# A change to a kernel

A Trainium2 kernel in Tile. Each change is traced through the code before it is run; then its result is given, and at the end why.

## The inputs

From the reference program:

~~~python
D_MODEL = 2048
BATCH = 1
SEQ = 256
DEPTH = 2
N_MEM = 256
GRID_W = 64
HEAD_DIM = 128
MIX_WIDTH = D_MODEL
MEM_HEADS = 4
MEM_WIDTH = MEM_HEADS * HEAD_DIM
TOK_WIDTH = MIX_WIDTH - MEM_WIDTH
CHUNK = 128
A_GROUPS = TOK_WIDTH // HEAD_DIM
A_GROUP_DIM = HEAD_DIM
Q_HEADS = TOK_WIDTH // HEAD_DIM
KV_HEADS = 4
Q_PER_KV = Q_HEADS // KV_HEADS
KV_WIDTH = KV_HEADS * HEAD_DIM
Q_BLOCK = 128
ROPE_THETA = 10000.0
ROPE_PAIRS = HEAD_DIM // 4
D_FF = ((8 * D_MODEL // 3 + 255) // 256) * 256
N_MIXERS = 2
N_A = (DEPTH + 1) // 2
N_B = DEPTH // 2
EPS = 1e-6
kernel_name = "hybrid_gmlp_axial_gqa_memory_encoder"
_drawn_inputs = setup_inputs
def setup_inputs(seed: int = 0) -> dict:
    key = jax.random.key(seed)
    ks = jax.random.split(key, 20)
    f32 = jnp.float32
    def nrm(k, shape, fan_in):
        return jax.random.normal(k, shape, f32) * (fan_in ** -0.5)
    def gain(k, shape):
        return 1.0 + 0.02 * jax.random.normal(k, shape, f32)
    return {
        "x": jax.random.normal(ks[0], (BATCH, SEQ, D_MODEL), f32),
        "mem": jax.random.normal(ks[1], (BATCH, N_MEM, D_MODEL), f32),
        "g_mix": gain(ks[2], (DEPTH, D_MODEL)),
        "g_ffn": gain(ks[3], (DEPTH, D_MODEL)),
        "w_in_a": nrm(ks[4], (N_A, D_MODEL, 2 * TOK_WIDTH + MEM_WIDTH), D_MODEL),
        "g_v_a": gain(ks[5], (N_A, TOK_WIDTH)),
        "w_spatial": nrm(ks[6], (N_A, A_GROUPS, CHUNK, CHUNK), CHUNK),
        "b_spatial": 0.02 * jax.random.normal(ks[7], (N_A, A_GROUPS, CHUNK), f32),
        "w_in_b": nrm(ks[8], (N_B, D_MODEL, TOK_WIDTH + 2 * KV_WIDTH + MEM_WIDTH), D_MODEL),
        "g_q_b": gain(ks[9], (N_B, HEAD_DIM)),
        "g_k_b": gain(ks[10], (N_B, HEAD_DIM)),
        "g_mem": gain(ks[11], (DEPTH, D_MODEL)),
        "w_mem_kv": nrm(ks[12], (DEPTH, D_MODEL, 2 * MEM_WIDTH), D_MODEL),
        "g_mq": gain(ks[13], (DEPTH, HEAD_DIM)),
        "g_mk": gain(ks[14], (DEPTH, HEAD_DIM)),
        "w_out": nrm(ks[15], (DEPTH, MIX_WIDTH, D_MODEL), MIX_WIDTH),
        "w_gate_up": nrm(ks[16], (DEPTH, D_MODEL, 2 * D_FF), D_MODEL),
        "w_down": nrm(ks[17], (DEPTH, D_FF, D_MODEL), D_FF),
    }
def setup_inputs(seed=0):
    import zlib
    import numpy as np
    out = dict(_drawn_inputs(seed))
    spreads = {}
    factors = {'g_mix': 3.162,
     'g_ffn': 3.025,
     'g_v_a': 4.681,
     'b_spatial': 4.845,
     'g_q_b': 8.0,
     'g_k_b': 8.0,
     'g_mem': 8.0,
     'g_mq': 8.0,
     'g_mk': 8.0}
    for name, (base, spread) in spreads.items():
        noise = np.random.default_rng([zlib.crc32(name.encode()), seed]).standard_normal(out[name].shape)
        drawn = base * np.exp(spread * noise) if base else spread * noise
        out[name] = __import__('jax').numpy.asarray(drawn.astype(out[name].dtype))
    for name, factor in factors.items():
        out[name] = (out[name] * factor).astype(out[name].dtype)
    return out
~~~

## The kernel

This version passes the check below.

~~~python
from contextlib import ExitStack
import numpy as np
import concourse.bass as bass
import concourse.tile as tile
from concourse import mybir
from concourse.masks import make_identity
from concourse._compat import with_exitstack
F32 = mybir.dt.float32
F32R = mybir.dt.float32r
AF = mybir.ActivationFunctionType
ALU = mybir.AluOpType
AX = mybir.AxisListType
P = 128
D = 2048
S = 256
DEPTH = 2
HD = 128
TOK = 1536
MEMW = 512
DFF = 5632
GRID_W = 64
ROPE_THETA = 10000.0
EPS = 1e-6
NB = 512
NT = S // P
KD = D // P
KC2 = 2
KC4 = 4
class Parts:
    def __init__(self):
        self.ap = {}
    def put(self, kc, t, hi, lo):
        self.ap[kc, t] = (hi, lo)
    def get(self, kc, t):
        return self.ap[kc, t]
@with_exitstack
def encoder(ctx: ExitStack, tc: tile.TileContext, x, mem, g_mix, g_ffn, w_in_a, g_v_a, w_spatial, b_spatial,
            w_in_b, g_q_b, g_k_b, g_mem, w_mem_kv, g_mq, g_mk, w_out, w_gate_up, w_down, rope_c, rope_s, out):
    nc = tc.nc
    PS = bass.MemoryType.PSUM
    const = ctx.enter_context(tc.tile_pool(name="const", bufs=1))
    xp = ctx.enter_context(tc.tile_pool(name="xp", bufs=1))
    hp = ctx.enter_context(tc.tile_pool(name="hp", bufs=16))
    ap_ = ctx.enter_context(tc.tile_pool(name="ap", bufs=44))
    wp = ctx.enter_context(tc.tile_pool(name="wp", bufs=4))
    kp = ctx.enter_context(tc.tile_pool(name="kp", bufs=2))
    sp = ctx.enter_context(tc.tile_pool(name="sp", bufs=4))
    dram = ctx.enter_context(tc.tile_pool(name="dram", bufs=1, space=bass.MemoryType.DRAM))
    psa = ctx.enter_context(tc.tile_pool(name="psa", bufs=4, space=PS))
    psm = ctx.enter_context(tc.tile_pool(name="psm", bufs=4, space=PS))
    uid = [0]
    def nm(s):
        uid[0] += 1
        return f"{s}_{uid[0]}"
    def big(dt=F32):
        return ap_.tile([P, NB], dt, tag="a", name=nm("a"))
    def small(n, long=False):
        return sp.tile([P, n], F32, tag=f"{'r' if long else 's'}{n}", name=nm(f"s{n}"), bufs=8 if long else 6)
    def misc():
        return psm.tile([P, NB], F32, tag="m", name=nm("m"))
    def v4(a):
        return a.rearrange("p (c n) -> p c n", n=P)
    def bcast4(col):
        return col.unsqueeze(2).to_broadcast([P, 4, P])
    junk = kp.tile([P, NB], F32, name="junk", bufs=1)
    clock = [0]
    queue = []
    def later(delay, fn):
        queue.append((clock[0] + delay, len(queue), fn))
    def tick():
        clock[0] += 1
        run_due(clock[0])
    def run_due(until):
        while True:
            due = sorted(q for q in queue if q is not None and q[0] <= until)
            if not due:
                return
            queue[due[0][1]] = None
            due[0][2]()
    def flush():
        run_due(1 << 30)
    ident = const.tile([P, P], F32, name="ident")
    make_identity(nc, ident)
    mhalf = const.tile([P, 8], F32, name="mhalf")
    nc.gpsimd.memset(mhalf, -0.5)
    X = [[xp.tile([P, NB], F32, name=f"x_{t}_{j}") for j in range(4)] for t in range(NT)]
    def load_x(t, j):
        nc.sync.dma_start(X[t][j], x[0, t * P:(t + 1) * P, j * NB:(j + 1) * NB])
    gst, gcol = {}, {}
    def load_gain(kind, g):
        gst[kind] = const.tile([32, P], F32, name=f"gst_{kind}")
        nc.scalar.dma_start(gst[kind], g.rearrange("l (c p) -> (l c) p", p=P))
    def gain_columns(kind):
        gcol[kind] = const.tile([P, 32], F32, name=f"gcol_{kind}")
        gps = misc()
        nc.tensor.transpose(gps[:, :32], gst[kind], ident[:32, :32])
        nc.vector.tensor_copy(gcol[kind], gps[:, :32])
    def gslice(kind, l):
        return gcol[kind][:, 16 * l:16 * l + 16]
    load_gain("mix", g_mix)
    nc.scalar.activation(junk[:, :8], mhalf, AF.Square)
    load_x(0, 0)
    gain_columns("mix")
    bst = const.tile([12, P], F32, name="bst")
    bcol = const.tile([P, 12], F32, name="bcol")
    rc = const.tile([P, NT, P], F32, name="rc")
    rs = const.tile([P, NT, P], F32, name="rs")
    ghead = {}
    def load_head_gain(key, src, scale=None):
        t = const.tile([P, P], F32, name=f"gh_{key}")
        nc.scalar.dma_start(t, src.partition_broadcast(P))
        if scale is not None:
            nc.gpsimd.tensor_scalar(t, t, scale, 0.0, ALU.mult, ALU.add)
        ghead[key] = t
    def load_rest_of_constants():
        load_gain("mem", g_mem)
        load_gain("ffn", g_ffn)
        nc.scalar.dma_start(bst, b_spatial[0])
        for l in range(DEPTH):
            load_head_gain(f"mq{l}", g_mq[l], HD ** -0.5)
            load_head_gain(f"mk{l}", g_mk[l])
        load_head_gain("q", g_q_b[0], HD ** -0.5)
        load_head_gain("k", g_k_b[0])
        nc.scalar.dma_start(rc, rope_c.rearrange("(t p) d -> p t d", p=P))
        nc.scalar.dma_start(rs, rope_s.rearrange("(t p) d -> p t d", p=P))
    def columns():
        gain_columns("mem")
        gain_columns("ffn")
        bps = misc()
        nc.tensor.transpose(bps[:, :12], bst, ident[:12, :12])
        nc.vector.tensor_copy(bcol, bps[:, :12])
    def rsqrt_mean(ss, n, width, r=None):
        m = small(n)
        nc.gpsimd.tensor_scalar(m, ss, 1.0 / width, EPS, ALU.mult, ALU.add)
        if r is None:
            r = small(n, long=True)
        nc.gpsimd.tensor_tensor(r, m, mhalf[:, :n], ALU.pow)
        return r
    def split(src, pool, tag, shape):
        hi = pool.tile(shape, F32R, tag=tag, name=nm("hi"))
        lo = pool.tile(shape, F32R, tag=tag, name=nm("lo"))
        nc.scalar.copy(hi, src)
        nc.vector.tensor_tensor(lo, src, hi.bitcast(F32), ALU.subtract)
        return hi, lo
    def matmul3(out, a, b, start, stop):
        nc.tensor.matmul(out, lhsT=a[0], rhs=b[0], start=start, stop=False)
        nc.tensor.matmul(out, lhsT=a[1], rhs=b[0], start=False, stop=False)
        nc.tensor.matmul(out, lhsT=a[0], rhs=b[1], start=False, stop=stop)
    def transpose4(src, dst):
        for c in range(4):
            nc.tensor.transpose(dst[:, c * P:(c + 1) * P], src[:, c * P:(c + 1) * P], ident)
    def square_sum(src, out):
        nc.scalar.activation(junk, src, AF.Square, accum_out=out)
    def norm_piece(src, t, j, g, parts, pool, tag):
        tp = misc()
        transpose4(src, tp)
        gained(tp, t, j, g, parts, pool, tag)
        return tp
    def gained(tp, t, j, g, parts, pool, tag):
        hi = pool.tile([P, 4, P], F32R, tag=tag, name=nm("hi"))
        lo = pool.tile([P, 4, P], F32R, tag=tag, name=nm("lo"))
        for c in range(4):
            gc = g[:, 4 * j + c:4 * j + c + 1]
            nc.scalar.activation(hi[:, c, :], v4(tp)[:, c, :], AF.Copy, scale=gc)
            nc.vector.scalar_tensor_tensor(lo[:, c, :], v4(tp)[:, c, :], gc, hi[:, c, :].bitcast(F32), ALU.mult,
                                           ALU.subtract)
            parts.put(4 * j + c, t, hi[:, c, :], lo[:, c, :])
    class Norm:
        def __init__(self):
            self.ss = [small(4, long=True) for _ in range(NT)]
        def add(self, src, t, j):
            square_sum(src, self.ss[t][:, j:j + 1])
        def finish(self, out=(None, None)):
            self.r = []
            for t in range(NT):
                tot = small(1)
                nc.vector.tensor_reduce(tot, self.ss[t], AX.X, ALU.add)
                self.r.append(rsqrt_mean(tot, 1, D, out[t]))
    class Linear:
        def __init__(self, parts, w, n0, nk=KD):
            self.parts, self.w, self.n0, self.left, self.first, self.raw = parts, w, n0, nk, True, {}
            self.acc = [psa.tile([P, NB], F32, tag="acc", name=nm("acc")) for _ in range(NT)]
        def fetch(self, k0, n):
            raw = wp.tile([P, KC4, NB], F32, tag="raw", name=nm("raw"), bufs=3)
            src = self.w[k0 * P:(k0 + n) * P, self.n0:self.n0 + NB]
            nc.sync.dma_start(raw[:, :n], src.rearrange("(c p) n -> p c n", p=P))
            self.raw[k0] = raw
        def run(self, units):
            for k0, n in units:
                if k0 not in self.raw:
                    self.fetch(k0, n)
                raw = self.raw.pop(k0)
                for s in range(0, n, KC2):
                    m = min(KC2, n - s)
                    rw = raw[:, s:s + m]
                    whi = wp.tile([P, KC2, NB], F32R, tag="whi", name=nm("whi"))[:, :m]
                    wlo = wp.tile([P, KC2, NB], F32R, tag="wlo", name=nm("wlo"), bufs=3)[:, :m]
                    nc.scalar.copy(whi, rw)
                    nc.vector.tensor_tensor(wlo, rw, whi.bitcast(F32), ALU.subtract)
                    self.left -= m
                    for t in range(NT):
                        for c in range(m):
                            matmul3(self.acc[t], self.parts.get(k0 + s + c, t), (whi[:, c, :], wlo[:, c, :]),
                                    self.first and c == 0, self.left == 0 and c == m - 1)
                    self.first = False
                    tick()
            return self.acc
    kd = [(k, KC4) for k in range(0, KD, KC4)]
    def linear(parts, w, n0, units=kd, nk=KD):
        return Linear(parts, w, n0, nk).run(units)
    def head_norm(acc, r, gain, rope=False):
        ss = small(8)
        for t in range(NT):
            for h in range(4):
                hs = slice(h * P, (h + 1) * P)
                nc.scalar.activation(junk[:, hs], acc[t][:, hs], AF.Square, scale=r[t],
                                     accum_out=ss[:, 4 * t + h:4 * t + h + 1])
        rh = rsqrt_mean(ss, 8, HD)
        res = []
        for t in range(NT):
            rr = small(4)
            nc.vector.tensor_scalar(rr, rh[:, 4 * t:4 * t + 4], r[t], None, ALU.mult)
            qn = big()
            for h in range(4):
                hs = slice(h * P, (h + 1) * P)
                nc.vector.scalar_tensor_tensor(qn[:, hs], acc[t][:, hs], rr[:, h:h + 1], gain, ALU.mult, ALU.mult)
            if rope:
                q5 = qn.rearrange("p (n a h e) -> p n a h e", a=2, h=2, e=32)
                t1 = big()
                nc.vector.tensor_tensor(v4(t1), v4(qn), rc[:, t, :].unsqueeze(1).to_broadcast([P, 4, P]), ALU.mult)
                t2 = big()
                t25 = t2.rearrange("p (n a h e) -> p n a h e", a=2, h=2, e=32)
                rs4 = rs[:, t, :].rearrange("p (a h e) -> p a h e", h=2, e=32)
                for h in range(2):
                    nc.vector.tensor_tensor(t25[:, :, :, h, :], q5[:, :, :, 1 - h, :],
                                            rs4[:, :, h, :].unsqueeze(1).to_broadcast([P, 4, 2, 32]), ALU.mult)
                nc.vector.tensor_tensor(t1, t1, t2, ALU.add)
                qn = t1
            res.append(qn)
        return res
    def heads_T(qn):
        hi = [ap_.tile([P, 2, S], F32R, tag="a", name=nm("hi")) for _ in range(2)]
        lo = [ap_.tile([P, 2, S], F32R, tag="a", name=nm("lo")) for _ in range(2)]
        for t in range(NT):
            ts = slice(t * P, (t + 1) * P)
            tp = misc()
            transpose4(qn[t], tp)
            for pr in range(2):
                src = v4(tp)[:, 2 * pr:2 * pr + 2, :]
                nc.scalar.copy(hi[pr][:, :, ts], src)
                nc.vector.tensor_tensor(lo[pr][:, :, ts], src, hi[pr][:, :, ts].bitcast(F32), ALU.subtract)
        return hi, lo
    def attend(qn, waits, keys, values, kv_of, kc0, parts):
        st = {}
        def head(p, h):
            return p[0][h // 2][:, h % 2, :], p[1][h // 2][:, h % 2, :]
        def queries():
            st["qT"] = heads_T(qn)
        def scores(pr):
            for h in (2 * pr, 2 * pr + 1):
                kp_ = head(keys(), kv_of(h))
                qp_ = head(st["qT"], h)
                sc = misc()
                for t in range(NT):
                    ts = slice(t * P, (t + 1) * P)
                    matmul3(sc[:, t * S:(t + 1) * S], (qp_[0][:, ts], qp_[1][:, ts]), kp_, True, True)
                nmx = small(2)
                nc.vector.tensor_reduce(nmx, sc.rearrange("p (t k) -> p t k", t=NT), AX.X, ALU.max, negate=True)
                pe = big()
                sm = small(2)
                for t in range(NT):
                    nc.scalar.activation(pe[:, t * S:(t + 1) * S], sc[:, t * S:(t + 1) * S], AF.Exp,
                                         bias=nmx[:, t:t + 1], accum_out=sm[:, t:t + 1])
                rcp = small(2)
                nc.vector.reciprocal(rcp, sm)
                for t in range(NT):
                    nc.vector.tensor_scalar(pe[:, t * S:(t + 1) * S], pe[:, t * S:(t + 1) * S], rcp[:, t:t + 1], None,
                                            ALU.mult)
                st["p", h] = pe
        def turn(pr):
            for h in (2 * pr, 2 * pr + 1):
                pn = st["p", h]
                pt = misc()
                for t in range(NT):
                    for kc in range(2):
                        nc.tensor.transpose(pt[:, kc * S + t * P:kc * S + (t + 1) * P],
                                            pn[:, t * S + kc * P:t * S + (kc + 1) * P], ident)
                st["t", h] = split(pt, ap_, "a", [P, NB])
        def weigh(pr):
            V = values()
            po = misc()
            for hh in range(2):
                h = 2 * pr + hh
                kv = kv_of(h)
                phi, plo = st["t", h]
                for kc in range(2):
                    vhi, vlo = V[kc]
                    vs, ks = slice(kv * P, (kv + 1) * P), slice(kc * S, (kc + 1) * S)
                    matmul3(po[:, hh * S:(hh + 1) * S], (vhi[:, vs], vlo[:, vs]), (phi[:, ks], plo[:, ks]),
                            kc == 0, kc == 1)
            hi, lo = split(po.rearrange("p (h s) -> p h s", h=2), ap_, "a", [P, 2, S])
            for hh in range(2):
                for t in range(NT):
                    ts = slice(t * P, (t + 1) * P)
                    parts.put(kc0 + 2 * pr + hh, t, hi[:, hh, ts], lo[:, hh, ts])
        later(waits[0], queries)
        for wait, f in zip(waits[1:], (scores, turn, weigh)):
            for pr in range(2):
                later(wait + pr, lambda f=f, pr=pr: f(pr))
    def scaled(acc, r):
        res = []
        for t in range(NT):
            hi = big(F32R)
            lo = big(F32R)
            nc.scalar.activation(hi, acc[t], AF.Copy, scale=r[t])
            nc.vector.scalar_tensor_tensor(lo, acc[t], r[t], hi.bitcast(F32), ALU.mult, ALU.subtract)
            res.append((hi, lo))
        return res
    memT = [[dram.tile([P, NB], F32, name=f"memT_{t}_{j}") for j in range(4)] for t in range(NT)]
    mem_r = [const.tile([P, 1], F32, name=f"mem_r{t}") for t in range(NT)]
    class Memory:
        def __init__(self, l):
            self.l, self.parts, self.r = l, Parts(), mem_r
            if l == 0:
                self.norm = Norm()
        def prep(self, delay, apart):
            def load(j, t):
                m = big()
                src = memT[t][j] if self.l else mem[0, t * P:(t + 1) * P, j * NB:(j + 1) * NB]
                nc.sync.dma_start(m, src)
                later(2, lambda: piece(m, j, t))
            def piece(m, j, t):
                g = gslice("mem", self.l)
                if self.l:
                    gained(m, t, j, g, self.parts, ap_, "a")
                    return
                tp = norm_piece(m, t, j, g, self.parts, ap_, "a")
                raw = big()
                nc.scalar.copy(raw, tp)
                nc.sync.dma_start(memT[t][j], raw)
                self.norm.add(m, t, j)
                if (j, t) == (3, NT - 1):
                    self.norm.finish(self.r)
            for j in range(4):
                for t in range(NT):
                    later(delay + apart * (NT * j + t), lambda j=j, t=t: load(j, t))
        def keys(self):
            acc = linear(self.parts, w_mem_kv[self.l], 0)
            kn = head_norm(acc, self.r, ghead[f"mk{self.l}"])
            def turn():
                self.kT = heads_T(kn)
            later(4, turn)
        def values(self):
            self.V = scaled(linear(self.parts, w_mem_kv[self.l], NB), self.r)
        def attend(self, acc, r, parts):
            attend(head_norm(acc, r, ghead[f"mq{self.l}"]), (4, 13, 17, 19), lambda: self.kT, lambda: self.V, lambda h: h,
                   TOK // P, parts)
    def add_residual(acc, j, norm, g, parts):
        def turn(t):
            norm_piece(X[t][j], t, j, g, parts, hp, "h")
            norm.add(X[t][j], t, j)
            if j == 3 and t == NT - 1:
                norm.finish()
        for t in range(NT):
            nc.vector.tensor_tensor(X[t][j], acc[t], X[t][j], ALU.add)
            later(1 + t, lambda t=t: turn(t))
    hT = Parts()
    norm = Norm()
    for l in range(DEPTH):
        cat = Parts()
        m = Memory(l)
        if l == 0:
            w = w_in_a[0]
            v = [[None] * 3 for _ in range(NT)]
            sb = [[None] * 3 for _ in range(NT)]
            ssv = [small(3, long=True) for _ in range(NT)]
            rv = [None] * NT
            wsT = [None] * 3
            gv = [None] * 3
            def load_spatial(i):
                a = big()
                nc.sync.dma_start(v4(a), w_spatial[0, 4 * i:4 * i + 4].rearrange("g t s -> t g s"))
                gv[i] = big()
                nc.scalar.dma_start(gv[i], g_v_a[0, i * NB:(i + 1) * NB].partition_broadcast(P))
                later(2, lambda: turn_spatial(i, a))
            def turn_spatial(i, a):
                tp = misc()
                transpose4(a, tp)
                wsT[i] = big()
                nc.scalar.copy(wsT[i], tp)
            def gate_rms(t):
                tot = small(1)
                nc.vector.tensor_reduce(tot, ssv[t], AX.X, ALU.add)
                rv[t] = rsqrt_mean(tot, 1, TOK)
                for c in range(3):
                    nc.vector.scalar_tensor_tensor(v[t][c], v[t][c], rv[t], gv[c], ALU.mult, ALU.mult)
            def gate(t, c):
                sps = misc()
                for g in range(4):
                    gs = slice(g * P, (g + 1) * P)
                    nc.tensor.matmul(sps[:, gs], lhsT=wsT[c][:, gs], rhs=v[t][c][:, gs], start=True, stop=True)
                sb[t][c] = big()
                nc.vector.tensor_tensor(v4(sb[t][c]), v4(sps), bcast4(bcol[:, 4 * c:4 * c + 4]), ALU.add)
            def turn_u(us, t, c):
                tp = misc()
                transpose4(us, tp)
                hi, lo = split(v4(tp), ap_, "a", [P, 4, P])
                for i in range(4):
                    cat.put(4 * c + i, t, hi[:, i, :], lo[:, i, :])
            def first_piece(j):
                for t in range(NT):
                    norm_piece(X[t][j], t, j, gslice("mix", 0), hT, hp, "h")
            def first_squares(j):
                for t in range(NT):
                    norm.add(X[t][j], t, j)
            lin = Linear(hT, w, TOK)
            lin.fetch(0, 1)
            load_x(1, 0)
            lin.fetch(1, 1)
            first_piece(0)
            lin.run([(0, 1)])
            for t in range(NT):
                load_x(t, 1)
            lin.run([(1, 1), (2, 2)])
            first_piece(1)
            for j in range(1, 4):
                lin.run([(4 * j, KC2)])
                if j < 3:
                    for t in range(NT):
                        load_x(t, j + 1)
                lin.run([(4 * j + 2, KC2)])
                if j < 3:
                    first_piece(j + 1)
            for j in range(4):
                first_squares(j)
            load_rest_of_constants()
            norm.finish()
            acc = lin.acc
            m.prep(1, 1)
            for i in range(3):
                later(10 + i, lambda i=i: load_spatial(i))
            later(0, columns)
            for c in range(3):
                if c:
                    acc = linear(hT, w, TOK + c * NB)
                for t in range(NT):
                    v[t][c] = big()
                    nc.scalar.activation(v[t][c], acc[t], AF.Gelu, scale=norm.r[t])
                    square_sum(v[t][c], ssv[t][:, c:c + 1])
            for t in range(NT):
                gate_rms(t)
                for c in range(3):
                    later(3 + 3 * t + c, lambda t=t, c=c: gate(t, c))
            m.attend(linear(hT, w, 2 * TOK), norm.r, cat)
            m.keys()
            m.values()
            for c in range(3):
                acc = linear(hT, w, c * NB)
                for t in range(NT):
                    u = big()
                    nc.scalar.activation(u, acc[t], AF.Gelu, scale=norm.r[t])
                    nc.vector.tensor_tensor(u, u, sb[t][c], ALU.mult)
                    later(1 + t, lambda u=u, t=t, c=c: turn_u(u, t, c))
        else:
            w = w_in_b[0]
            own = {}
            m.prep(20, 2)
            acc = linear(hT, w, TOK)
            kn = head_norm(acc, norm.r, ghead["k"], True)
            def turn_k(kn=kn):
                own["k"] = heads_T(kn)
            later(7, turn_k)
            own["v"] = scaled(linear(hT, w, TOK + MEMW), norm.r)
            for c in range(3):
                acc = linear(hT, w, c * NB)
                attend(head_norm(acc, norm.r, ghead["q"], True), (7, 8, 10, 12), lambda: own["k"], lambda: own["v"],
                       lambda h, c=c: (4 * c + h) // 3, 4 * c, cat)
            m.attend(linear(hT, w, TOK + 2 * MEMW), norm.r, cat)
            m.keys()
            m.values()
        hF = Parts()
        norm = Norm()
        units = kd if l else [(12, KC4), (0, KC4), (4, KC4), (8, KC4)]
        for j in range(4):
            add_residual(linear(cat, w_out[l], j * NB, units), j, norm, gslice("ffn", l), hF)
        aT = Parts()
        def turn_a(a, t, f):
            tp = misc()
            transpose4(a, tp)
            hi, lo = split(v4(tp), ap_, "a", [P, 4, P])
            for i in range(4):
                aT.put(4 * f + i, t, hi[:, i, :], lo[:, i, :])
        for f in range(DFF // NB):
            acc = linear(hF, w_gate_up[l], f * NB)
            sg = []
            for t in range(NT):
                a = kp.tile([P, NB], F32, tag="sg", name=nm("sg"), bufs=2)
                nc.scalar.activation(a, acc[t], AF.Silu, scale=norm.r[t])
                sg.append(a)
            acc = linear(hF, w_gate_up[l], DFF + f * NB)
            for t in range(NT):
                nc.vector.scalar_tensor_tensor(sg[t], acc[t], norm.r[t], sg[t], ALU.mult, ALU.mult)
                later(1 + t, lambda a=sg[t], t=t, f=f: turn_a(a, t, f))
        hT = Parts()
        norm = Norm()
        units = [(k, KC4) for k in range(0, DFF // P, KC4)]
        for j in range(4):
            acc = linear(aT, w_down[l], j * NB, units, DFF // P)
            if l < DEPTH - 1:
                add_residual(acc, j, norm, gslice("mix", l + 1), hT)
            else:
                for t in range(NT):
                    parts = 2 if j == 3 and t == NT - 1 else 1
                    for i in range(parts):
                        cs = slice(i * NB // parts, (i + 1) * NB // parts)
                        nc.vector.tensor_tensor(X[t][j][:, cs], acc[t][:, cs], X[t][j][:, cs], ALU.add)
                        eng = nc.scalar if i else nc.sync
                        eng.dma_start(out[0, t * P:(t + 1) * P, j * NB + cs.start:j * NB + cs.stop], X[t][j][:, cs])
    flush()
def rope_tables():
    n = HD // 4
    rows, cols = np.divmod(np.arange(S), GRID_W)
    freqs = np.float32(ROPE_THETA) ** (-np.arange(n, dtype=np.float32) / np.float32(n))
    ar = rows.astype(np.float32)[:, None] * freqs
    ac = cols.astype(np.float32)[:, None] * freqs
    c = np.concatenate([np.cos(ar), np.cos(ar), np.cos(ac), np.cos(ac)], axis=-1)
    s = np.concatenate([-np.sin(ar), np.sin(ar), -np.sin(ac), np.sin(ac)], axis=-1)
    return c.astype(np.float32), s.astype(np.float32)
_INS = ["x", "mem", "g_mix", "g_ffn", "w_in_a", "g_v_a", "w_spatial", "b_spatial", "w_in_b", "g_q_b", "g_k_b",
        "g_mem", "w_mem_kv", "g_mq", "g_mk", "w_out", "w_gate_up", "w_down"]
def kernel(**inputs):
    import concourse.bacc as bacc
    from concourse.bass_utils import run_bass_kernel_spmd
    nc = bacc.Bacc("TRN2", target_bir_lowering=False, num_devices=1)
    given = {name: np.ascontiguousarray(inputs[name]) for name in _INS}
    given["rope_c"], given["rope_s"] = rope_tables()
    arrays, args = {}, []
    for name, a in given.items():
        arrays[f"in_{name}"] = a
        args.append(nc.dram_tensor(f"in_{name}", a.shape, mybir.dt.from_np(a.dtype), kind="ExternalInput").ap())
    args.append(nc.dram_tensor("out_0", (1, S, D), F32, kind="ExternalOutput").ap())
    with tile.TileContext(nc, schedule_with_timeline_sim=True) as tc:
        encoder(tc, *args)
    res = run_bass_kernel_spmd(nc, [arrays], core_ids=[0])
    return res.results[0]["out_0"]
~~~

## The check

Each version is built for the chip and then run in the instruction-level simulator with its race detector on. The run must end, and the outputs must be finite and agree with the reference within bounds. A version can fail by a data race, a semaphore race, a deadlock, NaN or inf, wrong values, a read of memory that it has not written, or a refusal by the build. The simulator fills memory that was never written with NaN and refuses most reads of bytes that still belong to an earlier tile. Tile gives a tile its slot at its first write; tiles of one tag take their slots in the order in which the code first writes them, while other ready work may be reordered; a deadlock over slots is found when the kernel is built.

## Change 1, to the kernel above

~~~diff
--- before.py
+++ after.py
@@ -26,9 +26,12 @@
 KD = D // P
 KC2 = 2
 KC4 = 4
+MIX_TILES = 34
+FFN_TILES = 23
+W_TILES = 6
 class Parts:
     def __init__(self):
-        self.ap = {}
+        self.ap, self.whole = {}, {}
     def put(self, kc, t, hi, lo):
         self.ap[kc, t] = (hi, lo)
     def get(self, kc, t):
@@ -41,19 +44,19 @@
     const = ctx.enter_context(tc.tile_pool(name="const", bufs=1))
     xp = ctx.enter_context(tc.tile_pool(name="xp", bufs=1))
     hp = ctx.enter_context(tc.tile_pool(name="hp", bufs=16))
-    ap_ = ctx.enter_context(tc.tile_pool(name="ap", bufs=44))
-    wp = ctx.enter_context(tc.tile_pool(name="wp", bufs=4))
+    wp = ctx.enter_context(tc.tile_pool(name="wp", bufs=W_TILES))
     kp = ctx.enter_context(tc.tile_pool(name="kp", bufs=2))
     sp = ctx.enter_context(tc.tile_pool(name="sp", bufs=4))
     dram = ctx.enter_context(tc.tile_pool(name="dram", bufs=1, space=bass.MemoryType.DRAM))
     psa = ctx.enter_context(tc.tile_pool(name="psa", bufs=4, space=PS))
     psm = ctx.enter_context(tc.tile_pool(name="psm", bufs=4, space=PS))
+    room = {}
     uid = [0]
     def nm(s):
         uid[0] += 1
         return f"{s}_{uid[0]}"
-    def big(dt=F32):
-        return ap_.tile([P, NB], dt, tag="a", name=nm("a"))
+    def big(dt=F32, shape=None):
+        return room["p"].tile(shape or [P, NB], dt, tag="a", name=nm("a"))
     def small(n, long=False):
         return sp.tile([P, n], F32, tag=f"{'r' if long else 's'}{n}", name=nm(f"s{n}"), bufs=8 if long else 6)
     def misc():
@@ -136,9 +139,9 @@
             r = small(n, long=True)
         nc.gpsimd.tensor_tensor(r, m, mhalf[:, :n], ALU.pow)
         return r
-    def split(src, pool, tag, shape):
-        hi = pool.tile(shape, F32R, tag=tag, name=nm("hi"))
-        lo = pool.tile(shape, F32R, tag=tag, name=nm("lo"))
+    def split(src, shape):
+        hi = big(F32R, shape)
+        lo = big(F32R, shape)
         nc.scalar.copy(hi, src)
         nc.vector.tensor_tensor(lo, src, hi.bitcast(F32), ALU.subtract)
         return hi, lo
@@ -151,20 +154,23 @@
             nc.tensor.transpose(dst[:, c * P:(c + 1) * P], src[:, c * P:(c + 1) * P], ident)
     def square_sum(src, out):
         nc.scalar.activation(junk, src, AF.Square, accum_out=out)
-    def norm_piece(src, t, j, g, parts, pool, tag):
+    def norm_piece(src, t, j, g, parts, keep):
         tp = misc()
         transpose4(src, tp)
-        gained(tp, t, j, g, parts, pool, tag)
+        gained(tp, t, j, g, parts, keep)
         return tp
-    def gained(tp, t, j, g, parts, pool, tag):
-        hi = pool.tile([P, 4, P], F32R, tag=tag, name=nm("hi"))
-        lo = pool.tile([P, 4, P], F32R, tag=tag, name=nm("lo"))
+    def kept(dt, shape):
+        return hp.tile(shape, dt, tag="h", name=nm("h"))
+    def gained(tp, t, j, g, parts, keep):
+        hi = keep(F32R, [P, 4, P])
+        lo = keep(F32R, [P, 4, P])
         for c in range(4):
             gc = g[:, 4 * j + c:4 * j + c + 1]
             nc.scalar.activation(hi[:, c, :], v4(tp)[:, c, :], AF.Copy, scale=gc)
             nc.vector.scalar_tensor_tensor(lo[:, c, :], v4(tp)[:, c, :], gc, hi[:, c, :].bitcast(F32), ALU.mult,
                                            ALU.subtract)
             parts.put(4 * j + c, t, hi[:, c, :], lo[:, c, :])
+        parts.whole[j, t] = hi, lo
     class Norm:
         def __init__(self):
             self.ss = [small(4, long=True) for _ in range(NT)]
@@ -176,6 +182,12 @@
                 tot = small(1)
                 nc.vector.tensor_reduce(tot, self.ss[t], AX.X, ALU.add)
                 self.r.append(rsqrt_mean(tot, 1, D, out[t]))
+    def halves(raw, n):
+        hi = wp.tile([P, KC2, NB], F32R, tag="whi", name=nm("whi"))[:, :n]
+        lo = wp.tile([P, KC2, NB], F32R, tag="wlo", name=nm("wlo"))[:, :n]
+        nc.scalar.copy(hi, raw)
+        nc.vector.tensor_tensor(lo, raw, hi.bitcast(F32), ALU.subtract)
+        return [(hi[:, c, :], lo[:, c, :]) for c in range(n)]
     class Linear:
         def __init__(self, parts, w, n0, nk=KD):
             self.parts, self.w, self.n0, self.left, self.first, self.raw = parts, w, n0, nk, True, {}
@@ -192,15 +204,11 @@
                 raw = self.raw.pop(k0)
                 for s in range(0, n, KC2):
                     m = min(KC2, n - s)
-                    rw = raw[:, s:s + m]
-                    whi = wp.tile([P, KC2, NB], F32R, tag="whi", name=nm("whi"))[:, :m]
-                    wlo = wp.tile([P, KC2, NB], F32R, tag="wlo", name=nm("wlo"), bufs=3)[:, :m]
-                    nc.scalar.copy(whi, rw)
-                    nc.vector.tensor_tensor(wlo, rw, whi.bitcast(F32), ALU.subtract)
+                    parts = halves(raw[:, s:s + m], m)
                     self.left -= m
                     for t in range(NT):
                         for c in range(m):
-                            matmul3(self.acc[t], self.parts.get(k0 + s + c, t), (whi[:, c, :], wlo[:, c, :]),
+                            matmul3(self.acc[t], self.parts.get(k0 + s + c, t), parts[c],
                                     self.first and c == 0, self.left == 0 and c == m - 1)
                     self.first = False
                     tick()
@@ -208,6 +216,87 @@
     kd = [(k, KC4) for k in range(0, KD, KC4)]
     def linear(parts, w, n0, units=kd, nk=KD):
         return Linear(parts, w, n0, nk).run(units)
+    def activation_sums(a):
+        res = []
+        for c in (0, 2):
+            q = big(F32, [P, 4, P])
+            nc.vector.tensor_tensor(q[:, 0], a[1][:, c], a[1][:, c + 1], ALU.subtract)
+            nc.vector.tensor_tensor(q[:, 2], a[1][:, c], a[0][:, c], ALU.subtract)
+            nc.vector.tensor_tensor(q[:, 1], a[0][:, c], q[:, 0], ALU.subtract)
+            nc.vector.tensor_tensor(q[:, 3], a[0][:, c + 1], q[:, 1], ALU.subtract)
+            hi, lo = split(q, [P, 4, P])
+            res.append([(hi[:, i, :], lo[:, i, :]) for i in range(4)])
+        return res
+    class Pair:
+        def __init__(self, parts, sums, w, na, nb, order, fast):
+            self.parts, self.sums, self.w, self.na, self.nb = parts, sums, w, na, nb
+            self.order, self.fast, self.bank, self.part = order, fast, {}, {}
+            last = [i for i in order if i in fast][-1]
+            rest = [i for i in order if i not in fast]
+            for i in order:
+                raw = self.fetch(i)
+                (self.seven if i in fast else self.eight)(i, raw)
+                if i == last:
+                    self.inner()
+            self.outer(bool(rest))
+        def fetch(self, i):
+            raw = wp.tile([P, KC4, NB], F32, tag="raw", name=nm("raw"), bufs=3)
+            rows = slice(2 * i * P, (2 * i + 2) * P)
+            for cut, n0 in ((slice(1, 3), self.na), (slice(0, 4, 3), self.nb)):
+                nc.sync.dma_start(raw[:, cut], self.w[rows, n0:n0 + NB].rearrange("(c p) n -> p c n", p=P))
+            return raw
+        def add(self, name, a, b, i):
+            if name not in self.bank:
+                self.bank[name] = misc() if name in (1, 5, 6, 7) else psa.tile([P, NB], F32, tag="acc", name=nm("acc"))
+                self.part[name] = 0
+            some = len([x for x in self.order if x in self.fast])
+            many = len(self.order) - some
+            of = {1: some, 5: some, 6: some, 7: some, 8: 2 * many}.get(name, some + 2 * many)
+            self.part[name] += 1
+            matmul3(self.bank[name], a, b, self.part[name] == 1, self.part[name] == of)
+        def seven(self, i, raw):
+            T = room["p"].tile([P, KC4, NB], F32, tag="T", name=nm("T"), bufs=2)
+            nc.vector.tensor_tensor(T[:, 0:2], raw[:, 1:4:2], raw[:, 0:1].to_broadcast([P, 2, NB]), ALU.add)
+            nc.vector.tensor_tensor(T[:, 2], T[:, 0], raw[:, 3], ALU.add)
+            nc.vector.tensor_tensor(T[:, 3], T[:, 2], raw[:, 2], ALU.add)
+            W = halves(raw[:, 1:3], 2) + halves(raw[:, 3:4], 1)
+            V = halves(T[:, 0:2], 2) + halves(T[:, 2:4], 2)
+            get, (q5, s2, q7, q3) = self.parts.get, self.sums[i]
+            k0, k1 = 2 * i, 2 * i + 1
+            inner = [(1, get(k0, 0), W[0]), (5, q5, V[0]), (7, q7, V[1]), (6, s2, V[2])]
+            outer = [(2, get(k1, 0), W[1]), (3, q3, W[2]), (4, get(k1, 1), V[3])]
+            if self.bank:
+                inner, outer = inner[:1] + outer[:2], inner[1:] + outer[2:]
+            for some in (inner, outer):
+                for name, a, b in some:
+                    self.add(name, a, b, i)
+                tick()
+        def eight(self, i, raw):
+            w01, w00, w10, w11 = halves(raw[:, 0:2], 2) + halves(raw[:, 2:4], 2)
+            get, k0, k1 = self.parts.get, 2 * i, 2 * i + 1
+            for t, names in ((0, (2, 3)), (1, (4, 8))):
+                for name, pair in zip(names, ((w00, w10), (w01, w11))):
+                    self.add(name, get(k0, t), pair[0], i)
+                    self.add(name, get(k1, t), pair[1], i)
+                tick()
+        def inner(self):
+            b = self.bank
+            tmp = [room["p"].tile([P, NB], F32, tag=f"e{i}", name=nm("e"), bufs=1) for i in range(4)]
+            e, v, f, y = tmp
+            nc.scalar.copy(e, b[1])
+            nc.vector.tensor_tensor(v, b[6], e, ALU.subtract)
+            nc.vector.tensor_tensor(f, b[5], v, ALU.add)
+            nc.vector.tensor_tensor(v, b[7], v, ALU.add)
+            nc.vector.tensor_tensor(y, b[7], f, ALU.add)
+            self.tmp = tmp
+        def outer(self, rest):
+            b, (e, v, f, y) = self.bank, self.tmp
+            nc.vector.tensor_tensor(e, b[2], e, ALU.add)
+            nc.vector.tensor_tensor(v, b[4], v, ALU.subtract)
+            nc.vector.tensor_tensor(f, b[3], f, ALU.add)
+            if rest:
+                nc.vector.tensor_tensor(y, b[8], y, ALU.add)
+            self.out = [[e, f], [v, y]]
     def head_norm(acc, r, gain, rope=False):
         ss = small(8)
         for t in range(NT):
@@ -239,8 +328,8 @@
             res.append(qn)
         return res
     def heads_T(qn):
-        hi = [ap_.tile([P, 2, S], F32R, tag="a", name=nm("hi")) for _ in range(2)]
-        lo = [ap_.tile([P, 2, S], F32R, tag="a", name=nm("lo")) for _ in range(2)]
+        hi = [big(F32R, [P, 2, S]) for _ in range(2)]
+        lo = [big(F32R, [P, 2, S]) for _ in range(2)]
         for t in range(NT):
             ts = slice(t * P, (t + 1) * P)
             tp = misc()
@@ -285,7 +374,7 @@
                     for kc in range(2):
                         nc.tensor.transpose(pt[:, kc * S + t * P:kc * S + (t + 1) * P],
                                             pn[:, t * S + kc * P:t * S + (kc + 1) * P], ident)
-                st["t", h] = split(pt, ap_, "a", [P, NB])
+                st["t", h] = split(pt, [P, NB])
         def weigh(pr):
             V = values()
             po = misc()
@@ -298,7 +387,7 @@
                     vs, ks = slice(kv * P, (kv + 1) * P), slice(kc * S, (kc + 1) * S)
                     matmul3(po[:, hh * S:(hh + 1) * S], (vhi[:, vs], vlo[:, vs]), (phi[:, ks], plo[:, ks]),
                             kc == 0, kc == 1)
-            hi, lo = split(po.rearrange("p (h s) -> p h s", h=2), ap_, "a", [P, 2, S])
+            hi, lo = split(po.rearrange("p (h s) -> p h s", h=2), [P, 2, S])
             for hh in range(2):
                 for t in range(NT):
                     ts = slice(t * P, (t + 1) * P)
@@ -332,9 +421,9 @@
             def piece(m, j, t):
                 g = gslice("mem", self.l)
                 if self.l:
-                    gained(m, t, j, g, self.parts, ap_, "a")
+                    gained(m, t, j, g, self.parts, big)
                     return
-                tp = norm_piece(m, t, j, g, self.parts, ap_, "a")
+                tp = norm_piece(m, t, j, g, self.parts, big)
                 raw = big()
                 nc.scalar.copy(raw, tp)
                 nc.sync.dma_start(memT[t][j], raw)
@@ -357,7 +446,7 @@
                    TOK // P, parts)
     def add_residual(acc, j, norm, g, parts):
         def turn(t):
-            norm_piece(X[t][j], t, j, g, parts, hp, "h")
+            norm_piece(X[t][j], t, j, g, parts, kept)
             norm.add(X[t][j], t, j)
             if j == 3 and t == NT - 1:
                 norm.finish()
@@ -367,6 +456,8 @@
     hT = Parts()
     norm = Norm()
     for l in range(DEPTH):
+        scope = ExitStack()
+        room["p"] = scope.enter_context(tc.tile_pool(name=f"mix{l}", bufs=MIX_TILES, reuse_waits="tile"))
         cat = Parts()
         m = Memory(l)
         if l == 0:
@@ -404,12 +495,12 @@
             def turn_u(us, t, c):
                 tp = misc()
                 transpose4(us, tp)
-                hi, lo = split(v4(tp), ap_, "a", [P, 4, P])
+                hi, lo = split(v4(tp), [P, 4, P])
                 for i in range(4):
                     cat.put(4 * c + i, t, hi[:, i, :], lo[:, i, :])
             def first_piece(j):
                 for t in range(NT):
-                    norm_piece(X[t][j], t, j, gslice("mix", 0), hT, hp, "h")
+                    norm_piece(X[t][j], t, j, gslice("mix", 0), hT, kept)
             def first_squares(j):
                 for t in range(NT):
                     norm.add(X[t][j], t, j)
@@ -483,39 +574,63 @@
         units = kd if l else [(12, KC4), (0, KC4), (4, KC4), (8, KC4)]
         for j in range(4):
             add_residual(linear(cat, w_out[l], j * NB, units), j, norm, gslice("ffn", l), hF)
-        aT = Parts()
-        def turn_a(a, t, f):
-            tp = misc()
-            transpose4(a, tp)
-            hi, lo = split(v4(tp), ap_, "a", [P, 4, P])
-            for i in range(4):
-                aT.put(4 * f + i, t, hi[:, i, :], lo[:, i, :])
-        for f in range(DFF // NB):
-            acc = linear(hF, w_gate_up[l], f * NB)
-            sg = []
+        room.pop("p")
+        scope.close()
+        scope = ExitStack()
+        room["p"] = scope.enter_context(tc.tile_pool(name=f"ffn{l}", bufs=FFN_TILES, reuse_waits="tile"))
+        fast = [0, 1, 2, 3]
+        slow = [4, 5, 6, 7]
+        sums = {}
+        def feature_sums(j):
+            whole = []
             for t in range(NT):
-                a = kp.tile([P, NB], F32, tag="sg", name=nm("sg"), bufs=2)
-                nc.scalar.activation(a, acc[t], AF.Silu, scale=norm.r[t])
-                sg.append(a)
-            acc = linear(hF, w_gate_up[l], DFF + f * NB)
-            for t in range(NT):
-                nc.vector.scalar_tensor_tensor(sg[t], acc[t], norm.r[t], sg[t], ALU.mult, ALU.mult)
-                later(1 + t, lambda a=sg[t], t=t, f=f: turn_a(a, t, f))
+                hi, lo = hF.whole[j, t]
+                a = big(F32, [P, 4, P])
+                nc.vector.tensor_tensor(a, hi.bitcast(F32), lo.bitcast(F32), ALU.add)
+                whole.append(a)
+            sums[2 * j], sums[2 * j + 1] = activation_sums(whole)
+        later(2, lambda: feature_sums(0))
+        later(4, lambda: feature_sums(1))
         hT = Parts()
-        norm = Norm()
-        units = [(k, KC4) for k in range(0, DFF // P, KC4)]
-        for j in range(4):
-            acc = linear(aT, w_down[l], j * NB, units, DFF // P)
-            if l < DEPTH - 1:
-                add_residual(acc, j, norm, gslice("mix", l + 1), hT)
-            else:
-                for t in range(NT):
-                    parts = 2 if j == 3 and t == NT - 1 else 1
-                    for i in range(parts):
-                        cs = slice(i * NB // parts, (i + 1) * NB // parts)
-                        nc.vector.tensor_tensor(X[t][j][:, cs], acc[t][:, cs], X[t][j][:, cs], ALU.add)
-                        eng = nc.scalar if i else nc.sync
-                        eng.dma_start(out[0, t * P:(t + 1) * P, j * NB + cs.start:j * NB + cs.stop], X[t][j][:, cs])
+        next_norm = Norm()
+        chunks = [range(0, 4), range(4, 8), range(8, 11)]
+        for chunk in chunks:
+            aT = Parts()
+            def turn_a(a, t, f, aT=aT):
+                tp = misc()
+                transpose4(a, tp)
+                hi, lo = split(v4(tp), [P, 4, P])
+                for i in range(4):
+                    aT.put(4 * f + i, t, hi[:, i, :], lo[:, i, :])
+            for f in chunk:
+                order = slow + fast if f == 0 else fast + slow
+                g = Pair(hF, sums, w_gate_up[l], f * NB, DFF + f * NB, order, fast)
+                for t in range(NT):
+                    a = kp.tile([P, NB], F32, tag="sg", name=nm("sg"), bufs=2)
+                    nc.scalar.activation(a, g.out[t][0], AF.Silu, scale=norm.r[t])
+                    nc.vector.scalar_tensor_tensor(a, g.out[t][1], norm.r[t], a, ALU.mult, ALU.mult)
+                    wait = 3 if f == chunk[-1] else 2 * len(fast) + 3
+                    later(wait + t, lambda a=a, t=t, f=f: turn_a(a, t, f))
+            units = [(4 * f, KC4) for f in chunk]
+            last = chunk is chunks[-1]
+            for j in range(4):
+                acc = linear(aT, w_down[l], j * NB, units, KC4 * len(chunk))
+                if not last:
+                    for t in range(NT):
+                        nc.vector.tensor_tensor(X[t][j], acc[t], X[t][j], ALU.add)
+                elif l < DEPTH - 1:
+                    add_residual(acc, j, next_norm, gslice("mix", l + 1), hT)
+                else:
+                    for t in range(NT):
+                        parts = 2 if j == 3 and t == NT - 1 else 1
+                        for i in range(parts):
+                            cs = slice(i * NB // parts, (i + 1) * NB // parts)
+                            nc.vector.tensor_tensor(X[t][j][:, cs], acc[t][:, cs], X[t][j][:, cs], ALU.add)
+                            eng = nc.scalar if i else nc.sync
+                            eng.dma_start(out[0, t * P:(t + 1) * P, j * NB + cs.start:j * NB + cs.stop], X[t][j][:, cs])
+        norm = next_norm
+        room.pop("p")
+        scope.close()
     flush()
 def rope_tables():
     n = HD // 4
~~~

### Trace

1. The diff in order, a line each.
 - Constants: `MIX_TILES = 34`, `FFN_TILES = 23`, `W_TILES = 6`; `Parts` gains `whole`.
 - Pools: `ap` (44 slots, tag `a`) goes; `whi` and `wlo` get 6 slots each; `big` draws from `room["p"]`.
 - `split`, `gained`, `norm_piece`, `heads_T`: they allocate through `big` or `kept` (tag `h`, 16 slots); `whole[j, t]` is stored.
 - `halves` replaces the inline weight split in `Linear.run`.
 - `activation_sums` and `Pair` are new: tags `T` (2), `e0`..`e3` (1 each), banks 1, 5, 6, 7 from `m`, banks 2, 3, 4, 8 from `acc`.
 - Main loop: pool `mix{l}` for the mixer, then `ffn{l}`; gate/up through `Pair`; down projection in chunks `range(0, 4), range(4, 8), range(8, 11)`, added to `X` chunk by chunk.

2. SBUF space, since the total may be near the limit. `xp` 8 x 2048 = 16384; `hp` 32768; `wp` raw 24576, whi 24576, wlo 24576; `kp` 6144. These make 129024. `mix` adds 69632. `ffn` adds 23 x 2048 = 47104, `T` 2 x 8192 = 16384, `e` 8192: 71680, so 200704. Constants come to about 8.2 KB and `sp` under 1.8 KB with 32-byte padding, so about 210720. The Trainium skill's SBUF page gives about 208 KiB usable, 212992 bytes. It fits.

3. Is the seven-product algebra right? `fetch` puts W[k0,na] in raw1, W[k1,na] in raw2, W[k0,nb] in raw0, W[k1,nb] in raw3: B00, B10, B01, B11. T0 = B00+B01, T1 = B11+B01, T2 = T0+B11, T3 = T2+B10. The sums are q0 = A10-A11, q1 = A00-q0, q2 = A10-A00, q3 = A01-q1. In `inner`, v = M6-M1, f = M5+v, v = M7+v, y = M7+f. Expanded, v is A11(B00+B01+B11) - A10 B00, so `b[4] - v` gives A10 B00 + A11 B10. f plus M3 gives A00 B01 + A01 B11, and y is A10 B01 + A11 B11. e plus b[2] is A00 B00 + A01 B10. All four blocks are right, and `self.out = [[e, f], [v, y]]` is indexed by token tile, then gate or up.

4. Do start and stop counts agree? `some` = 4, `many` = 4. Bank 8 gets 2 adds per slow index, 8, and `of` is 8. Banks 2, 3, 4 get 4 + 8 = 12, and `of` is 12. Banks 1, 5, 6, 7 get 4. Each owns a whole bank, so no start flag clears another group.

5. Can a queued transpose ask for an `m` slot while banks 1, 5, 6, 7 hold all four? For f = 0 the order is slow first, ticks 1 to 8. The residual turns fall at ticks 1 and 2, `feature_sums` at 2 and 4, before the fast half. For a later `Pair` in the same chunk the fast half takes ticks 1 to 8 and `inner` follows; `turn_a` waits `2 * len(fast) + 3` = 11, so it runs at ticks 11 and 12, in the slow half. After a chunk's last f the wait is 3, inside the down projection. The `m` slots are free at each point.

6. Are names written before use? `sums[0]` to `sums[3]` are set at ticks 2 and 4; `seven` for f = 0 begins after tick 8. hF chunks 12 and 13 are first read by `eight(6)`, after tick 4, while their turns ran at ticks 1 and 2. The last f of a four-f chunk is read after tick 6 of the down projection and put at ticks 3 and 4. For the three-f chunk it is read after tick 4, and `tick()` runs the put first. `turn_a` is rebound only after these runs. That closes.

7. Does tag `a` of `ffn{l}` hold what must be live? Each `feature_sums` makes two `whole` tiles and, for each of two pairs, a `q` plus the `hi, lo` of `split`. `whole` and `q` are dead after the split; the `hi, lo` tiles stay. That is 4 per call, 8 for two calls, read by `self.sums[i]` in every `Pair` up to f = 10. So 8 slots are held from f = 0 to f = 10.

8. Now the activations. `hi, lo = split(v4(tp), [P, 4, P])` takes two slots per (f, t). Chunk 0 has f = 0..3 and t = 0, 1, so 4 x 2 x 2 = 16 tiles, each read by all four down projections j = 0..3. Slots in use: after f = 0, 12; f = 1, 16; f = 2, 20. For f = 3, t = 0 takes 22, t = 1 `hi` takes 23, and t = 1 `lo` is the 24th against `FFN_TILES = 23`.

9. Can one of the 23 be released before that `lo` is written? The sums are needed by f = 4, whose work comes later. An aT tile of f = 0 goes free only when j = 3 has read it. Could reordering let the t = 0 matmuls of every j run ahead, freeing the t = 0 tiles of f = 0? PSUM might allow it: the t = 0 accumulators complete and hand on their slots, while those of t = 1 stay open.

10. The weight slots decide that question. The f = 3 unit of each j makes two `whi` tiles (k chunks 12-13 and 14-15), and both are read by t = 1 matmuls that need the missing `lo` for `matmul3`'s second product or come behind it in the accumulation. So j = 0 holds 2 `whi`, j = 1 holds 2, j = 2 holds 2: all 6 of `W_TILES`. The first `whi` of j = 3 comes after them in the tag's order and has no slot. j = 3 therefore never reads f = 0, no aT tile is released, and the `lo` never gets a slot. The cycle is: `lo` of (3, 1) waits for j = 3, j = 3 waits for a `whi`, the `whi` waits for matmuls on that `lo`.

11. Remaining places. `hp`: hF fills 16 slots and the next layer's hT first writes in the last chunk, after the last `Pair`; fine. At the close of `mix{l}` the pending residual turns use `kept`, not the closed pool. DVE reads of PSUM in `inner` and `outer` take one PSUM operand each, which the Trainium skill's PSUM page allows.

12. Weighing: algebra, counts, ticks and space close. The slot count is certain on every schedule, in the first FFN chunk of layer 0: 8 + 16 = 24 live tiles against 23, with step 10 closing the reordering escape. The forecast is a slot deadlock, found when the kernel is built.

Verdict before the run: it deadlocks (chance of passing: 4 in 100).

### Result

The version deadlocked.

~~~text
DeadlockException: Deadlock detected!
Tile a_887_4432 (needed by I-4434, InstTensorTensor from kernel.py::146) is waiting for a slot of tag 'a' of pool 'ffn0' (bufs=23); all of that tag's slots are held by a_552_2925, a_553_2926, a_555_2934, a_556_2935, a_565_2982, a_566_2983, a_568_2991, a_569_2992, a_693_3520, a_694_3521, a_696_3541, a_697_3542, a_773_3881, a_774_3882, a_776_3902, a_777_3903, a_853_4242, a_854_4243, a_856_4263, a_857_4264, a_881_4406, a_882_4407, a_886_4431.
Tile whi_945_4789 (needed by I-4791, InstTensorCopy from kernel.py::188) is waiting for a slot of tag 'whi' of pool 'wp' (bufs=6); all of that tag's slots are held by whi_894_4471, whi_896_4487, whi_916_4611, whi_918_4627, whi_938_4751, whi_940_4767.
Tile raw_959_4889 (needed by I-4890, InstDMACopy from kernel.py::198) is waiting for a slot of tag 'raw' of pool 'wp' (bufs=3); all of that tag's slots are held by raw_944_4787, raw_949_4821, raw_954_4855.
If the tiles on a line above must be live at the same time, raise bufs= for their tag or give some of them another tag.
  line 657, in kernel: with tile.TileContext(nc, schedule_with_timeline_sim=True) as tc:
~~~

## Trying a fix

Steps 8 and 10 found this. The waiting `a_887_4432` is the `lo` for f = 3, t = 1, the 24th live tile against `bufs=23`; `whi_945_4789` is the first weight tile of j = 3, and `raw_959_4889` queues behind it. The pool must supply 24 slots.

~~~diff
--- before.py
+++ after.py
@@ -28,5 +28,5 @@
 KC4 = 4
 MIX_TILES = 34
-FFN_TILES = 23
+FFN_TILES = 24
 W_TILES = 6
 class Parts:
~~~

With 24 slots the 8 sum tiles and 16 activation tiles of a four-f chunk all fit, so j = 3 can read f = 0 and release tiles for the next chunk. Space is tight: 202752 bytes for the large pools, 8224 for constants and 1792 for `sp` make 212768, just under the limit of about 212,800. The other risk is `mix1` with 34 slots, where the rope temporaries need a release by the queued score matmuls, which do not wait on that tag. Chance of passing: 88 in 100.

The patched version passed the check.

The run confirms that 24 slots in `ffn0` and `ffn1` suffice, that the larger pool still fits in SBUF, and that `mix1` completes with `MIX_TILES = 34`; it does not confirm the forecast's exact byte total, and the patched version was not run on a chip. The patch cures the fault at the cost of 2048 bytes per partition. It gives up no overlap and no part of the change.

## Why change 1 failed

A slot is held until the last reader of its tile, so a tag needs at least as many slots as there are tiles that must be live together. The rule comes from the code's reads and from the message. Before the change the pool `ap` had 44 slots, exactly the 11 x 2 x 2 activation tiles that the down projection rereads, and no `sums` tiles lived beside them.

On a chip. The build stops while the instructions are being ordered, so no program exists and nothing reaches a chip.

The trace in hindsight. The forecast was right, by the right cause. Steps 7 and 8 decided it with the count of 24 against 23, and step 10 with the `whi` slots. Step 9 asked whether reordering could free a slot; the message settles that it could not. The patched version confirms the count, since one more slot was enough.

To carry over. When a change gives a phase its own pool, add up per tag the tiles that outlive the loop and those that a later loop rereads on every pass, and compare with `bufs`; then check whether another tag's slots stop the reader that would free one.
